# A change to a kernel

A Trainium2 kernel in Tile. Each change is traced through the code before it is run; then its result is given, and at the end why.

## The inputs

From the reference program:

~~~python
D_MODEL = 1024
BATCH = 1
SEQ = 1024
DEPTH = 1
DEC_BATCH = 1
DEC_SEQ = 32
PAST_LEN = 128
CHUNK = 64
N_PAST_CHUNKS = 8
ATT_HEADS = 8
ATT_HEAD_DIM = 64
ATT_WIDTH = ATT_HEADS * ATT_HEAD_DIM
MAX_REL = 256
REL_SIZE = MAX_REL + CHUNK
M_HEADS = 4
M_HEAD_DIM = 128
M_WIDTH = M_HEADS * M_HEAD_DIM
CONV_W = 4
D_FF = -(-8 * D_MODEL // (3 * 256)) * 256
IN_WIDTH = 3 * ATT_WIDTH + 4 * M_WIDTH + 2 * M_HEADS + 2 * D_MODEL
EPS = 1e-6
NEG = -1e30
kernel_name = 'hybrid_stream_bandattn_mlstm_step'
_drawn_inputs = setup_inputs
def setup_inputs(seed: int = 0) -> dict:
    key = jax.random.key(seed)
    ks = jax.random.split(key, 32)
    f32 = jnp.float32
    D = D_MODEL
    def nrm(k, shape, scale):
        return jax.random.normal(k, shape, f32) * scale
    pc = min(N_PAST_CHUNKS * CHUNK, PAST_LEN)
    b_if = jnp.concatenate([
        nrm(ks[14], (DEPTH, M_HEADS), 0.1),
        jnp.linspace(3.0, 6.0, M_HEADS, dtype=f32)[None, :] + nrm(ks[15], (DEPTH, M_HEADS), 0.1),
    ], axis=-1)
    return {
        'x_prompt': nrm(ks[0], (BATCH, SEQ, D), 1.0),
        'x_sample': nrm(ks[1], (DEC_BATCH, DEC_SEQ, D), 1.0),
        'cache_k': nrm(ks[2], (DEPTH, DEC_BATCH, pc, ATT_HEADS, ATT_HEAD_DIM), 1.0),
        'cache_v': nrm(ks[3], (DEPTH, DEC_BATCH, pc, ATT_HEADS, ATT_HEAD_DIM), 1.0),
        'state_conv': nrm(ks[4], (DEPTH, DEC_BATCH, CONV_W - 1, 2 * M_WIDTH), 1.0),
        'state_C': nrm(ks[5], (DEPTH, DEC_BATCH, M_HEADS, M_HEAD_DIM, M_HEAD_DIM), 1.0),
        'state_n': nrm(ks[6], (DEPTH, DEC_BATCH, M_HEADS, M_HEAD_DIM), 1.0),
        'state_m': nrm(ks[7], (DEPTH, DEC_BATCH, M_HEADS), 1.0),
        'c_prompt': nrm(ks[8], (BATCH, D), 1.0),
        'c_sample': nrm(ks[9], (DEC_BATCH, D), 1.0),
        'w_ada': nrm(ks[10], (DEPTH, D, 6 * D), 0.5 * D ** -0.5),
        'b_ada': nrm(ks[11], (DEPTH, 6 * D), 0.02),
        'g_mix': 1.0 + nrm(ks[12], (DEPTH, D), 0.02),
        'w_in': nrm(ks[13], (DEPTH, D, IN_WIDTH), D ** -0.5),
        'b_if': b_if,
        'conv_w': nrm(ks[16], (DEPTH, CONV_W, 2 * M_WIDTH), CONV_W ** -0.5),
        'conv_b': nrm(ks[17], (DEPTH, 2 * M_WIDTH), 0.02),
        'rel_bias': nrm(ks[18], (DEPTH, ATT_HEADS, REL_SIZE), 0.5),
        'mh_gain': 1.0 + nrm(ks[19], (DEPTH, M_WIDTH), 0.02),
        'w_br_att': nrm(ks[20], (DEPTH, ATT_WIDTH, D), ATT_WIDTH ** -0.5),
        'w_br_mlstm': nrm(ks[21], (DEPTH, M_WIDTH, D), M_WIDTH ** -0.5),
        'w_out': nrm(ks[22], (DEPTH, D, D), D ** -0.5),
        'g_ffn': 1.0 + nrm(ks[23], (DEPTH, D), 0.02),
        'w_gate_up': nrm(ks[24], (DEPTH, D, 2 * D_FF), D ** -0.5),
        'w_down': nrm(ks[25], (DEPTH, D_FF, D), D_FF ** -0.5),
        'g_final': 1.0 + nrm(ks[26], (D,), 0.02),
    }
def setup_inputs(seed=0):
    import zlib
    import numpy as np
    out = dict(_drawn_inputs(seed))
    spreads = {}
    factors = {'cache_k': 3.1, 'rel_bias': 4.908, 'mh_gain': 28.668, 'g_ffn': 8.0, 'g_final': 7.47}
    for name, (base, spread) in spreads.items():
        noise = np.random.default_rng([zlib.crc32(name.encode()), seed]).standard_normal(out[name].shape)
        drawn = base * np.exp(spread * noise) if base else spread * noise
        out[name] = jnp.asarray(drawn.astype(out[name].dtype))
    for name, factor in factors.items():
        out[name] = (out[name] * factor).astype(out[name].dtype)
    return out
~~~

## The kernel

This version passes the check below. Parts that the changes do not touch are left out, as marked.

~~~python
from contextlib import ExitStack
import concourse.bass as bass
import concourse.tile as tile
from concourse import mybir
from concourse.masks import make_identity
from concourse._compat import with_exitstack
F32 = mybir.dt.float32
F32R = mybir.dt.float32r
BF16 = mybir.dt.bfloat16
AF = mybir.ActivationFunctionType
ALU = mybir.AluOpType
ENG = mybir.EngineType
PSUM = bass.MemoryType.PSUM
DRAM = bass.MemoryType.DRAM
P = 128
D = 1024
S = 1024
TS = 32
T = S + TS
NT = 352
TILES = [(0, NT), (NT, 2 * NT), (2 * NT, 3 * NT)]
KD = D // P
# ... lines 23 to 31 left out
NB = 9
NC = NB * MH
QA, KA, VA, QM, KM, VM, OM, GT, GA, GM = 0, 512, 1024, 1536, 2048, 2560, 3072, 3584, 3592, 4616
R_ADA, R_GMIX, R_GFFN, R_GAIN, R_CW, R_CB, R_C = 0, 48, 56, 64, 68, 100, 108
# ... lines 36 to 111 left out
def hybrid_stream_step(
    ctx: ExitStack,
    tc: tile.TileContext,
    x_t, cache_k, cache_v, state_conv, state_C, state_n, state_m,
    params, c_rows, w_ada, w_mod, w_in, w_gt, b_if, rel, w_br_att, w_br_mlstm, w_out, w_gate_up, w_down, g_final, g_cols,
    y_rows, y_end, new_k_p, new_v_p, new_conv_p, new_C_p, new_n_p, new_m_p,
    new_k_s, new_v_s, new_conv_s, new_C_s, new_n_s, new_m_s,
    dbg=None,
):
    nc = tc.nc
    dbg = dbg or {}
    pe, act, dve, pool, sp = nc.tensor, nc.scalar, nc.vector, nc.gpsimd, nc.sync
    w_out, w_down = w_out[0], w_down[0]
    w_bra, w_brm, w_gu = w_br_att[0], w_br_mlstm[0], w_gate_up[0]
    cp = ctx.enter_context(tc.tile_pool(name="const", bufs=1))
    slots = ctx.enter_context(tc.tile_pool(name="slots", bufs=16))
    wraw = ctx.enter_context(tc.tile_pool(name="wraw", bufs=3))
    wsp = ctx.enter_context(tc.tile_pool(name="wsp", bufs=4))
    tmp = ctx.enter_context(tc.tile_pool(name="tmp", bufs=4))
    dr = ctx.enter_context(tc.tile_pool(name="scratch", bufs=1, space=DRAM))
    mm_cm = tc.tile_pool(name="mm", bufs=3, space=PSUM)
    mm = mm_cm.__enter__()
    ps_cm = tc.tile_pool(name="ps", bufs=1, space=PSUM)
    ps = ps_cm.__enter__()
    if "auto" not in dbg:
        ctx.enter_context(tc.manual_schedule(engines={ENG.PE, ENG.Activation, ENG.DVE, ENG.Pool}))
    uid = [0]
    def nm(s):
        uid[0] += 1
        return f"{s}_{uid[0]}"
    def slot(shape, dt=F32):
        return slots.tile(shape, dt, tag="s", name=nm("s"))
    def tmpt(shape=(P, T), dt=F32):
        return tmp.tile(list(shape), dt, tag="t", name=nm("t"))
    def mmt():
        return mm.tile([P, 512], F32, tag="mm", name=nm("mm"))
    def ps_s():
        return ps.tile([P, 1024], F32, tag="S", name=nm("psS"))
    def ps_t():
        return ps.tile([P, 1024], F32, tag="PT", name=nm("psT"))
    def ps_v():
        return ps.tile([P, 512], F32, tag="pv", name=nm("psV"))
    def f(ap):
        return ap.bitcast(F32)
    side = Side()
    W = Weights()
    ident = cp.tile([P, P], F32, name="ident")
    make_identity(nc, ident)
    ones = cp.tile([P, 2], F32, name="ones")
    pool.memset(ones, 1.0)
    mhalf = cp.tile([P, 16], F32, name="mhalf")
    pool.memset(mhalf, -0.5)
    roots = cp.tile([P, 2, NB], F32, name="roots")
    pool.memset(roots, 1.0)
    NR = R_C + 16
    cols = cp.tile([P, NR], F32, name="cols")
    act.dma_start(cols, params)
    crows = tmpt((2, D))
    act.dma_start(crows, c_rows)
    sil_d = dr.tile([2, D], F32, name="sil_d")
    csil = cp.tile([P, KD, 2], F32, name="csil")
    def bc2(ap):
        return ap.unsqueeze(1).to_broadcast([P, 2, KD])
    def bcast_cols(dst, col, widths, base):
        at, i = base, 0
        while i < len(widths):
            pt = mmt()
            o, start = 0, at
            while i < len(widths) and o + widths[i] <= 512:
                n = widths[i]
                pe.transpose(pt[:, o:o + n], col[:n, i:i + 1].to_broadcast([n, P]), ident[:n, :n])
                o += n
                i += 1
            act.activation(dst[:, start:start + o], pt[:, :o], AF.Copy)
            at += o
    xres = dr.tile([KD, P, T], F32, name="xres")
    xTp = [slot([P, 2, T]) for _ in range(KD // 2)]
    xTs = [xTp[j // 2][:, j % 2] for j in range(KD)]
    CUT = TILES[2][0]
    first_cols = (KA, VA, QA)
    first_ws = [wraw.tile([P, KD, P], F32, tag="wraw", name=nm("wraw")) for _ in first_cols]
# ... lines 193 to 225 stand in the diff
    acc = tmpt()
    def silu_cols():
        act.activation(csil, cols[:, R_C:R_C + 16].rearrange("p (c k) -> p k c", c=2), AF.Silu)
        dve.scalar_tensor_tensor(gb1, cols[:, R_ADA + 8:R_ADA + 16], 1.0, gm1, op0=ALU.add, op1=ALU.mult)
    def square_of(j, n):
        return sq2[:, j % 2, j // 2 % 3 * n:(j // 2 % 3 + 1) * n] if j else acc[:, :n]
    def square(j, n, lo, hi):
        act.activation(square_of(j, n), xTs[j][:, lo:hi], AF.Square)
    def add_square(j, n):
        dve.tensor_tensor(acc[:, :n], acc[:, :n], square_of(j, n), op=ALU.add)
    def square_sum(j, lo, hi):
        n = hi - lo
        o = sq2[:, j % 2, :n] if j else acc[:, :n]
        act.activation(o, xTs[j][:, lo:hi], AF.Square)
        if j:
            dve.tensor_tensor(acc[:, :n], acc[:, :n], o, op=ALU.add)
    def token_sums(a0, n, at, r):
        for i, a in enumerate(range(0, n, P)):
            b = min(a + P, n)
            pe.matmul(tok[:b - a, at + r * i:at + r * (i + 1)], acc[:, a:b], ones[:, 0:1].to_broadcast([P, r]),
                      start=(i == 0), stop=True, skip_group_check=True)
    def token_roots(t, n, at, r):
        x = roots[:, :, 3 * t:3 * t + 3]
        m = n - 2 * P
        p3 = tok[:, at:at + 3 * r].rearrange("p (i r) -> p i r", r=r)[:, :, 0]
        if m == P:
            dve.tensor_scalar(x[:, 0], p3, 1.0 / D, EPS, op0=ALU.mult, op1=ALU.add)
# ... lines 253 to 266 stand in the diff
        for c, a, b in col_segments(lo, hi):
            x = xTs[j][:, a:b]
            if c == 0:
                dve.scalar_tensor_tensor(x, x, s1[:, 0, j:j + 1], RB[:, a:b], op0=ALU.mult, op1=ALU.mult)
            else:
                pool.tensor_tensor(x, x, RB[:, a:b], op=ALU.mult)
    def high_h(j, lo, hi):
        if lo == 0:
            hs.append(slot([P, 2, T], F32R))
        for c, a, b in col_segments(lo, hi):
            x, h = xTs[j][:, a:b], hs[j][:, 0, a:b]
            if c == 0:
                act.activation(h, x, AF.Identity, bias=sh1[:, 0, j:j + 1])
            else:
                act.activation(x, x, AF.Identity, scale=s1[:, 1, j:j + 1], bias=sh1[:, 1, j:j + 1])
                act.activation(h, x, AF.Copy)
    def low_h(j, lo, hi):
        for c, a, b in col_segments(lo, hi):
            x, o, h = xTs[j][:, a:b], hs[j][:, 1, a:b], f(hs[j][:, 0, a:b])
            if c == 0:
                dve.scalar_tensor_tensor(o, x, sh1[:, 0, j:j + 1], h, op0=ALU.add, op1=ALU.subtract)
            else:
                pool.tensor_tensor(o, x, h, op=ALU.subtract)
    def wsplit_tile():
        return wsp.tile([P, 2, 4, P], F32R, tag="wsp", name=nm("wsp"))
    def split_to(dst, src, eng=dve):
        act.activation(dst[:, 0], src, AF.Copy)
        eng.tensor_tensor(dst[:, 1], src, f(dst[:, 0]), op=ALU.subtract)
    def weight(parts, nk, uses=3, home=None):
        def load():
            raw = wraw.tile([P, KD, P], F32, tag="wraw", name=nm("wraw"))
            k = 0
            for src in parts:
                if len(src.shape) == 3:
                    n = src.shape[1]
                    sp.dma_start(raw[:, k:k + n], src)
                else:
                    n = src.shape[0] // P
                    sp.dma_start(raw[:, k:k + n], src.rearrange("(k p) c -> p k c", p=P))
                k += n
            return raw
        def split(raw):
            if home is slots:
                t = slot([P, 2, KD, P], F32R)
                wt = [t[:, :, :4], t[:, :, 4:]]
            else:
                wt = [wsplit_tile() for _ in range(0, nk, 4)]
            for i, t in enumerate(wt):
                n = min(4, nk - 4 * i)
                split_to(t[:, :, :n], raw[:, 4 * i:4 * i + n], pool if (W.done or home is slots) and not hm_n[1] else dve)
            return wt
        return [load, split, uses, None, 0 if home is slots else -(-nk // 4)]
    def unit(w, w0, xt, lo, hi, last=True):
        wt = W.use(w)
        pt = mmt()
        n = len(xt)
        for k in range(n):
            for q, (a, b) in enumerate(PASSES):
                pe.matmul(pt[:, :hi - lo], wt[(w0 + k) // 4][:, a, (w0 + k) % 4], xt[k][:, b, lo:hi],
                          start=(k == 0 and q == 0), stop=(k == n - 1 and q == 2))
            if k % 2 == 0 and k:
                side.flush(1)
            if k % 2 == 1:
                side.tick()
        if last:
            W.used(w)
        return pt[:, :hi - lo]
    first = {}
    def first_high(i, half):
        w, raw = W.blocks[i], first_ws[i]
        if half == 0:
            if i < 2:
                w[3] = [wsplit_tile(), wsplit_tile()]
            else:
                t = slot([P, 2, KD, P], F32R)
                w[3] = [t[:, :, :4], t[:, :, 4:]]
        act.activation(w[3][half][:, 0], raw[:, 4 * half:4 * half + 4], AF.Copy)
    def first_low(i, half):
        hi, lo = (W.blocks[i][3][half][:, x] for x in (0, 1))
        dve.tensor_tensor(lo, first_ws[i][:, 4 * half:4 * half + 4], f(hi), op=ALU.subtract)
    def first_units(put_k, put_v, put_q):
        early, late = TILES[:2], TILES[2]
        act.activation(silu1, ones, AF.Silu)
# ... lines 350 to 388 stand in the diff
            (a, b), (lo, hi) = PASSES[q], TILES[t]
            out = last[i] if t == 2 else pts[i][t]
            pe.matmul(out[:, :hi - lo], W.blocks[i][3][k // 4][:, a, k % 4], hs[k][:, b, lo:hi],
                      start=(k == 0 and q == 0), stop=(k == KD - 1 and q == 2))
        def products(k, q):
            for i in range(3):
                for t in range(2):
                    product(k, i, q, t)
        def late_h(k):
            if 0 <= k < KD:
                scaled_x(k, *late)
            if 0 <= k - 1 < KD:
                high_h(k - 1, *late)
            if 0 <= k - 2 < KD:
                low_h(k - 2, *late)
        for t in range(2):
# ... lines 405 to 411 stand in the diff
        products(0, 1)
        scaled_x(2, 0, CUT)
        low_h(1, 0, CUT)
        high_h(2, 0, CUT)
        ada_done(7, psS)
        products(0, 2)
        for k in range(1, KD):
            products(k, 0)
            if k == 1:
                for j in range(4):
                    square(j, NT, *late)
            if k + 2 < KD:
                scaled_x(k + 2, 0, CUT)
            if k + 1 < KD:
                low_h(k + 1, 0, CUT)
            if k + 2 < KD:
                high_h(k + 2, 0, CUT)
            if k == 1:
                for j in range(4, 6):
                    square(j, NT, *late)
                for j in range(1, 4):
                    add_square(j, NT)
                first_high(0, 1)
                first_low(0, 1)
            if k == 2:
                for j in range(6, KD):
                    square(j, NT, *late)
                for i in range(1, 3):
                    first_high(i, 1)
                for j in range(4, KD):
                    add_square(j, NT)
                for i in range(1, 3):
                    first_low(i, 1)
            products(k, 1)
# ... lines 446 to 455 stand in the diff
                act.activation(RB[:, late[0]:late[1]], tok[:, :NT], AF.Copy)
            for i in {5: (0, 1, 2), 6: (3, 4), 7: (5, 6)}.get(k, ()):
                late_h(i)
            products(k, 2)
        for k in range(7, KD + 2):
            late_h(k)
        for i in range(2):
            put_k(*early[i], pts[0][i][:, :NT])
        for i in range(2):
            put_v(*early[i], pts[1][i][:, :NT])
        for i in range(2):
            put_q(*early[i], pts[2][i][:, :NT])
        for k in range(KD):
            for q in range(3):
                for i in range(2):
                    product(k, i, q, 2)
        for i in range(3):
            first[id(W.blocks[i])] = [None, None] + [p[:, :NT] for p in last[i:i + 1]]
        for w, n in zip(W.blocks, (3, 3, 2)):
            for _ in range(n):
                W.used(w)
    def units(w):
        done = first.get(id(w))
        for t, (lo, hi) in enumerate(TILES):
            if done is None or t >= len(done):
                yield lo, hi, unit(w, 0, hs, lo, hi)
            elif done[t] is not None:
                yield lo, hi, done[t]
    gp_cm = tc.tile_pool(name="gates", bufs=1)
    gp = gp_cm.__enter__()
    att_cm = tc.tile_pool(name="att", bufs=2)
    ap_ = att_cm.__enter__()
    ya_d = dr.tile([4, P, T], F32, name="ya_d")
    g_d = dr.tile([16, P, T], F32, name="g_d")
    m_d = dr.tile([NC, P], F32, name="m_d")
    def w_cols(c0, home=None):
        return weight([in_block(c0)], KD, 3, home)
    plan = []
    att_q, att_k, att_v, vst_t, kf_t, vf_t = {}, {}, {}, {}, {}, {}
    def k_block(hp):
        w = w_cols(KA + hp * P)
        kfs = []
        def put(lo, hi, pt):
            if lo == 0:
                att_k[hp] = slot([P, 2, T], F32R)
                kfs.append(ap_.tile([P, T - 512], F32, tag="kf", name=nm("kf"), bufs=1))
            kt, kf = att_k[hp], kfs[0]
            for hh, (u, v) in enumerate(ROWS):
                act.activation(kt[u, hh, lo:hi], pt[u], AF.Copy)
            a = max(lo, 512)
            if a < hi:
                act.activation(kf[:, a - 512:hi - 512], pt[:, a - lo:], AF.Copy)
            for hh, (u, v) in enumerate(ROWS):
                dve.tensor_tensor(kt[v, hh, lo:hi], pt[u], f(kt[u, hh, lo:hi]), op=ALU.subtract)
        def run():
            for lo, hi, pt in units(w):
                put(lo, hi, pt)
            kf = kfs[0]
            W.advance()
            sp.dma_start(new_k_p[hp], kf[:, :512])
            sp.dma_start(new_k_s[hp], kf[:, 512:])
            if hp:
                side.later += [lambda: None] * 3
        run.w = w
        run.put = put
        return run
    def sample_tail(src, out, hp):
        pt = mmt()
        pe.transpose(pt[:TS, :P], src, ident)
        stg = ap_.tile([TS, P], F32, tag="stgs", name=nm("stg"), bufs=1)
        dve.tensor_copy(stg, pt[:TS, :P])
        sp.dma_start(out[0, 0].rearrange("t h d -> t (h d)")[:, hp * P:(hp + 1) * P], stg)
        return stg
    def put_tokens(pt, out, hp):
        stg = ap_.tile([P, 4, P], F32, tag="stg", name=nm("stg"), bufs=1)
        act.activation(stg, pt.rearrange("p (i c) -> p i c", i=4), AF.Copy)
        act.dma_start(out[0, 0].rearrange("(i p) h d -> p i (h d)", p=P)[:, :, hp * P:(hp + 1) * P], stg)
    def v_block(hp):
        w = w_cols(VA + hp * P)
        vfs = []
# ... lines 536 to 561 left out
    def v_tail(hp, vf, g):
        if g == 0:
            att_v[hp] = slot([P, KD, 2, 2, DH], F32R)
        pt = mmt()
# ... lines 566 to 571 left out
    def v_sample(hp, vf):
        vst = vst_t[hp] = ap_.tile([TS, 2, 2, DH], F32R, tag="vst", name=nm("vst"))
        stg = sample_tail(vf[:, S:T], new_v_s, hp)
# ... lines 575 to 578 left out
    def q_block(hp):
        w = w_cols(QA + hp * P, None if hp else slots)
        def put(lo, hi, pt):
            if lo == 0:
                att_q[hp] = slot([P, 2, T], F32R)
                q_raw[hp] = tmpt()
                if hp == 0:
                    ada_load(0)
                    ql = slot([P, 2, T], F32R)
# ... lines 588 to 623 left out
    def cache_keys(ckv):
        t = slot([P, 2, 2, 512], F32R)
# ... lines 626 to 642 left out
    def attention(hp):
        kt, qt = att_k[hp], att_q[hp]
        ql = q_low[0]
        if hp:
            low_queries(hp, 0, T)
# ... lines 648 to 651 left out
        def scores(it):
# ... lines 653 to 674 left out
            else:
                n, w, ck = TS, P + TS, ckv_t[0]
                for o, b, keys in ((0, P, ck[:, hh, hp]), (P, w, kt[:, hh, S:T])):
                    for i, x in enumerate((qt, ql)):
                        pe.matmul(sc[:TS, o:b], x[:, hh, S:T], keys, start=(i == 0), stop=(i == 1))
# ... lines 680 to 766 left out
    def mlstm_setup():
# ... lines 768 to 771 left out
        sp.dma_start(bif, bass.AP(b_if.tensor, b_if.offset, [[0, P], [1, 8]]))
        pool.memset(vms[:, :, :, P:P + 1], 1.0)
    def vm_block(pr):
        wd = 256 + (8 if pr == 0 else 0)
        def load():
            raw = slot([P, KD, 264])
# ... lines 778 to 782 left out
        def split(raw):
            wh, wl = slot([P, KD, 264], F32R), slot([P, KD, 264], F32R)
# ... lines 785 to 791 left out
        def run():
            side.flush()
            vp = vm[pr] = slot([P, 8, 2, P + 1])
# ... lines 795 to 849 left out
        pt = mmt()
# ... lines 851 to 861 left out
        pt = mmt()
# ... lines 863 to 873 left out
        pt = mmt()
# ... lines 875 to 893 left out
        pt = mmt()
# ... lines 895 to 912 left out
        pt = mmt()
# ... lines 914 to 918 left out
    def conv_block(b):
        w = w_cols(QM + b * P)
        def run():
            h = b % MH
            if qk[h] is None:
                qk[h] = slot([P, 2, T])
# ... lines 925 to 936 left out
    def conv_tail(b, xin, dst):
        cuts = ((dst[:, 0:S], 0, S), (dst[:, S:T], S + 3, TS))
        for o, x0, n in cuts:
            act.activation(o, xin[:, x0:x0 + n], AF.Identity, bias=cols[:, R_CB + b:R_CB + b + 1],
                           scale=cols[:, R_CW + b:R_CW + b + 1])
# ... lines 942 to 944 left out
        for j in range(1, 4):
            for o, x0, n in cuts:
                dve.scalar_tensor_tensor(o, xin[:, x0 + j:x0 + j + n],
                                         cols[:, R_CW + 8 * j + b:R_CW + 8 * j + b + 1], o,
# ... lines 949 to 954 left out
    def mlstm(pr):
# ... lines 956 to 966 left out
        hT = slot([P, 2, T])
# ... lines 968 to 974 left out
        def first(i):
            n = P if i < 8 else TS
            t0 = i * P
# ... lines 978 to 980 left out
            sp.dma_start(mb, bass.AP(src.tensor, src.offset, [[0, P], [P, 2], [1, P]]))
            pa = ps_s()
            for hh in range(2):
                pe.matmul(pa[:n, hh * P:hh * P + n], qk[h0 + hh][:, 1, t0:t0 + n], qk[h0 + hh][:, 0, t0:t0 + n],
                          start=True, stop=True)
                pe.transpose(pa[:n, 512 + hh * P:512 + (hh + 1) * P], qk[h0 + hh][:, 1, t0:t0 + n], ident)
# ... lines 987 to 997 left out
            return pa, Wt, kw, n, t0
# ... lines 999 to 1001 left out
        def second(i, Wt, kw, n, t0):
# ... lines 1003 to 1009 left out
            for hh in range(2):
                pe.matmul(pn[:n, 512 + hh * 129:512 + (hh + 1) * 129], qk[h0 + hh][:, 0, t0:t0 + n], C[:, hh],
# ... lines 1012 to 1038 left out
            pool.tensor_tensor(dn[:n, 3], dn[:n, 2], mhalf[:n, 0:2], op=ALU.pow)
# ... lines 1040 to 1044 left out
        def third(num, n, t0):
# ... lines 1046 to 1048 left out
            for hh in range(2):
                act.activation(hT[:, hh, t0:t0 + n], pt[:, hh * P:hh * P + n], AF.Copy,
                               scale=cols[:, R_GAIN + h0 + hh:R_GAIN + h0 + hh + 1])
        a, b, c = {}, {}, {}
        for i in range(NB + 3):
# ... lines 1054 to 1058 left out
            if 0 <= i - 2 < NB:
                num, dn, n, t0 = b.pop(i - 2)
                scaled(num, dn, n)
                c[i - 2] = (num, n, t0)
            if i < NB:
                weigh(a[i][0], a[i][1], a[i][3])
            if 0 <= i - 1 < NB:
                _, Wt, kw, n, t0 = a.pop(i - 1)
                b[i - 1] = second(i - 1, Wt, kw, n, t0) + (n, t0)
# ... lines 1068 to 1070 left out
    amod2 = cp.tile([P, 4, 2, KD], F32, name="amod2")
    gt1, sh2, s2, gt2 = (amod2[:, i] for i in range(4))
    def ada_tile():
        return gp.tile([P, 512], F32, tag="wa", name=nm("wa"), bufs=2)
    ada_tiles = {}
    def ada_load(n):
        if n < 64:
            half, b = divmod(n, 32)
            wa = ada_tiles[n] = ada_tile()
            sp.dma_start(wa, w_mod[half, b])
    def ada_rest():
        junk = gp.tile([P, 512], BF16, tag="junk", name="junk", bufs=1)
        sums = gp.tile([P, 2, 4, 2, KD], F32, tag="sums", name="sums", bufs=1)
        for half in range(2):
            crow = tmpt((P, 2, 512))
            c0 = sil_d[:, half * 512:(half + 1) * 512]
            sp.dma_start(crow, bass.AP(c0.tensor, c0.offset, [[0, P], [D, 2], [1, 512]]))
            for _ in range(4):
                yield
            for b in range(32):
                wa = ada_tiles.pop(half * 32 + b)
                for c in range(2):
                    at = sums[:, half, b // KD, c, b % KD:b % KD + 1]
                    dve.tensor_tensor_reduce(junk, wa, crow[:, c], 1.0, 0.0, ALU.mult, ALU.add, at)
# ... lines 1095 to 1098 left out
        r0 = R_ADA + 2 * KD
        bias = cols[:, r0:r0 + 4 * KD].rearrange("p (v j) -> p v j", v=4)
# ... lines 1101 to 1103 left out
        dve.tensor_tensor(s2, s2, bc2(cols[:, R_GFFN:R_GFFN + KD]), op=ALU.mult)
# ... lines 1105 to 1107 left out
    def om_block(b):
        w = w_cols(OM + b * P)
        def run():
            if b % 2 == 0:
                om[b // 2] = slot([P, 2, T])
# ... lines 1113 to 1117 left out
    def branch_operands():
        for b in range(4):
# ... lines 1120 to 1122 left out
            y = slot([P, 2, T], F32R)
# ... lines 1124 to 1130 left out
        for b in range(4):
            raw = tmpt()
            sp.dma_start(raw, ya_d[b])
            y = slot([P, 2, T], F32R)
# ... lines 1135 to 1179 left out
    for _, blocks, _, _ in segs:
        for run in blocks:
            W.add(run.w)
    class Seven:
        def __init__(self, src):
# ... lines 1185 to 1203 left out
            def block(src, names=(), ld=lambda: None):
                def split(_):
# ... lines 1206 to 1220 left out
    class Fifteen:
# ... lines 1222 to 1255 left out
        def block(self, dst, x=None, op=None, y=None, loads=()):
# ... lines 1257 to 1269 left out
            def split(_):
# ... lines 1271 to 1276 left out
    def last_blocks(src):
# ... lines 1278 to 1288 left out
        return [[load if i == 0 else lambda: None, lambda _, i=i: split(i), 2, None, 1] for i in range(3)]
# ... lines 1290 to 1328 left out
    for i, (before, blocks, gen, steps) in enumerate(segs):
# ... lines 1330 to 1346 left out
    def x2_tile(dt=F32):
        return x2p.tile([P, 2, T], dt, tag="x2", name=nm("x2"), bufs=4)
    xq = [x2_tile() for _ in range(4)]
# ... lines 1350 to 1358 left out
    for j in range(KD):
# ... lines 1360 to 1362 left out
        sp.dma_start(x2[j], x_t[j])
        mg = slot([P, 2, T], F32R)
# ... lines 1365 to 1379 left out
    def statistics(lo, hi):
        subs = [(a, min(a + P, hi)) for a in range(lo, hi, P)]
        pt = ps_v()
# ... lines 1383 to 1389 left out
        for n in sorted({b - a for a, b in subs}):
            ns = [i for i, (a, b) in enumerate(subs) if b - a == n]
            dve.tensor_scalar(rs[:n, 0, ns[0]:ns[-1] + 1], pt[:n, ns[0]:ns[-1] + 1], 1.0 / D, EPS,
                              op0=ALU.mult, op1=ALU.add)
        pool.tensor_tensor(rs[:, 1], rs[:, 0], mhalf[:, :4], op=ALU.pow)
        return rs, [b - a for a, b in subs]
    def second_norm(tiles):
        todo, known = [], {}
        for i, (lo, hi) in enumerate(tiles):
            if i == 0:
                yield
                known[lo] = statistics(lo, hi)
                for _ in range(5):
# ... lines 1403 to 1406 left out
            for j in range(KD):
                if len(h2) <= j:
                    h2.append(slot([P, 2, T], F32R))
# ... lines 1410 to 1430 left out
    a_d = dr.tile([NF, P, T], F32, name="a_d")
    thirds = [slice(lo, hi) for lo, hi in TILES]
    FORMS = [[None] * 4 for _ in range(15)]
# ... lines 1434 to 1436 left out
    def pipelined(items):
        last = []
        for sums, dst, src in items:
            for eng, o, x, op, y in sums:
                eng.tensor_tensor(o, x, y, op=op)
            last.append((dst, src))
            yield from parts_of(last)
        for _ in range(2):
            last.append((None, None))
            yield from parts_of(last)
    def parts_of(last):
        if last[-2:-1] and last[-2][0] is not None:
            dst, src = last[-2]
            act.activation(dst[:, 0], src, AF.Copy)
        if last[-3:-2] and last[-3][0] is not None:
            dst, src = last[-3]
# ... lines 1453 to 1456 left out
    def early_forms():
# ... lines 1458 to 1460 left out
        def form(r, p, i, *sums):
            while i >= len(room) or room[i] is None:
                t, n = slot([P, 2, T], F32R), i - i % 3
# ... lines 1464 to 1515 left out
    def up_unit(fb, t, sl, at):
        lo, hi = t
        pu = unit(w_f[fb][1], 0, h2, lo, hi)
        dve.tensor_tensor(at[:, lo:hi], pu, sl, op=ALU.mult)
# ... lines 1520 to 1555 left out
    for fb in range(2, NPLAIN):
        at = tmpt()
        for t in (TILES[1], TILES[2], TILES[0]):
# ... lines 1559 to 1561 left out
            up_unit(fb, t, gate_unit(fb, t), at)
        sp.dma_start(a_d[fb], at)
# ... lines 1564 to 1591 left out
    def fifteen_products(x, rows, done, beside):
        first = set()
        left = [(i, n) for ps in PARTS.values() for i, n, _ in ps]
# ... lines 1595 to 1618 left out
    def hk_row():
        return hk_pool[0].tile([P, T], F32, tag="row", name=nm("row"))
# ... lines 1621 to 1637 left out
    def late_steps(r):
        if r == LATE[0]:
            side.drain(job)
        for _ in range(2):
            if job in side.jobs:
                side.step(job)
    for i in range(0, len(fifteen), 2):
# ... lines 1645 to 1647 left out
        def run(x, rows):
            fifteen_products(x, [y for _, _, y in rows], lambda i, n: rows[i][0].complete(*rows[i][1:], n), late_steps)
# ... lines 1650 to 1657 left out
    xq = [x2_tile() for _ in range(4)]
# ... lines 1659 to 1661 left out
    FIRST = BEFORE + 3 * KD
# ... lines 1663 to 1667 left out
    operands = [{n: [None] * 4 for n in NAMES} for _ in range(NSEVEN)]
# ... lines 1669 to 1676 left out
    def plan_group(g, fetch_at, sums_at, work_at, behind=()):
# ... lines 1678 to 1682 left out
        def subtract(dst, x, y, at=work_at):
            steps.append((at, 1, lambda: dve.tensor_tensor(block(*dst), block(*x), block(*y), op=ALU.subtract)))
# ... lines 1685 to 1699 left out
    def plan():
# ... lines 1701 to 1710 left out
        at = FIRST + 28
        raws = {}
        def fetch(k):
# ... lines 1714 to 1716 left out
            steps.append((at, 0, run))
        def split(k):
# ... lines 1719 to 1722 left out
            steps.append((max(need, at + (2 if k < 14 else 28)), 1, run))
        for k in range(NF + 2):
# ... lines 1725 to 1728 left out
            if k % 2 == 1 and k < 2 * KD:
                fetch_step(at + 8, x2[k // 2], xres[k // 2])
# ... lines 1731 to 1738 left out
    at = tmpt()
    for c in range(2):
# ... lines 1741 to 1758 left out
        last = third_tile()
        act.activation(last, x, AF.Copy)
        dve.tensor_tensor(last, last, y, op=ALU.subtract)
        outs.append(last)
        for t, o in zip(thirds, outs):
            if c == 0:
                act.activation(at[:, t], o, AF.Silu)
            else:
                dve.tensor_tensor(at[:, t], o, at[:, t], op=ALU.mult)
    sp.dma_start(a_d[NF - 1], at)
    cs = []
    for _ in range(3):
        t = slot([P, 3, cut])
# ... lines 1772 to 1808 left out
    last = None
    for g in range(NSEVEN):
        for j in range(4):
            last = seven_down(seven_d[g][j], g, cs[j], cs[j + 4], last)
    last()
    class End:
        def __init__(self):
            self.cuts = [(a, min(a + P, T)) for a in range(cut, T, P)]
            self.py = [(bank(512), bank(512)) for _ in self.cuts]
            self.st = sl_pool[0].tile([P, 4, 3], F32, tag="est", name=nm("est"), bufs=1)
            pool.memset(self.st, 1.0)
            self.ys = [tmpt((P, D)) for _ in self.cuts]
        def take(self, j0, j1, part):
            for i, (a, b) in enumerate(self.cuts):
# ... lines 1823 to 1826 left out
                act.activation(self.ys[i][:n, j0 * P:j1 * P], py[:n, (j0 - 4 * h) * P:(j1 - 4 * h) * P], AF.Square,
                               scale=D ** -0.5, accum_out=self.st[:n, part, i:i + 1])
# ... lines 1829 to 1836 left out
        def last(self):
            self.take(KD - 1, KD, 2)
            st = self.st
            for i in range(3):
                pool.tensor_tensor(st[:, 0, i:i + 1], st[:, 0, i:i + 1], st[:, 2, i:i + 1], op=ALU.add)
                pool.tensor_tensor(st[:, 3, i:i + 1], st[:, 0, i:i + 1], mhalf[:, 0:1], op=ALU.pow)
            for i, (y, py, (a, b)) in enumerate(zip(self.ys, self.py, self.cuts)):
# ... lines 1844 to 1846 left out
                for eng, cs in ((act, slice(0, 512)), (sp, slice(512, D))):
                    eng.dma_start(y_end[a - cut:b - cut, cs], y[:n, cs])
    def finish_some():
# ... lines 1850 to 1863 left out
        pt = bank(8)
        rs = sl_pool[0].tile([P, 2, 8], F32, tag="fst", name=nm("fst"), bufs=1)
        dve.memset(rs[:, 0], 1.0)
        subs = [(a, min(a + P, cut)) for a in range(0, cut, P)]
        whole = cut // P
        for i, (a, b) in enumerate(subs):
            pe.matmul(pt[:b - a, i:i + 1], known[:, a:b], ones[:, 0:1], start=True, stop=True)
        for n, u, v in ((P, 0, whole), (cut - whole * P, whole, len(subs))):
            dve.tensor_scalar(rs[:n, 0, u:v], pt[:n, u:v], 1.0 / D, EPS, op0=ALU.mult, op1=ALU.add)
        pool.tensor_tensor(rs[:, 1, :6], rs[:, 0, :6], mhalf[:, :6], op=ALU.pow)
        yield
        yield
        bcast_cols(rb, rs[:, 1], [b - a for a, b in subs], 0)
        yield
        for j in range(KD):
            x = x2[j][:, :cut]
            dve.scalar_tensor_tensor(x, x, gcols[:, j:j + 1], rb[:, :cut], op0=ALU.mult, op1=ALU.mult)
            sp.dma_start(y_rows[j], x)
            yield
    gB = tmpt((P, D))
    sp.dma_start(gB, bass.AP(g_final.tensor, g_final.offset, [[0, P], [1, D]]))
    gcols = sl_pool[0].tile([P, KD], F32, tag="gcols", name="gcols", bufs=1)
    sp.dma_start(gcols, g_cols)
    job = side.start(finish_some(), 28, 80)
    for j in range(KD):
        if j == KD - 1:
            side.drain(job)
            end = End()
        acc = bank()
        for w, (k0, k1) in zip(w_d1[j], chunks):
            wt = W.use(w)
            for k in range(k0, k1):
                while steps and (min(k + 4, NF - 1), 2) not in piece_of:
                    steps.pop(0)[2]()
                for q, (u, v) in enumerate(PASSES):
                    pe.matmul(acc, wt[(k - k0) // 4][:, u, (k - k0) % 4], piece_of[k, 2][:, v],
                              start=(k == 0 and q == 0), stop=(k == NF - 1 and q == 2))
                if k % 2 == 1:
                    side.tick()
            W.used(w)
            if j == KD - 1 and k0 == 0:
                end.ahead()
        while steps:
            steps.pop(0)[2]()
        for c, a, b in col_segments(cut, T):
            dve.scalar_tensor_tensor(x2[j][:, a:b], acc[:, a - cut:b - cut], gt2[:, c, j:j + 1], x2[j][:, a:b],
                                     op0=ALU.mult, op1=ALU.add)
    end.last()
    close_sl()
    pb_cm.__exit__(None, None, None)
    mm_cm.__exit__(None, None, None)
_PARAMS = ["b_ada", "g_mix", "g_ffn", "mh_gain", "conv_w", "conv_b", "c_prompt", "c_sample"]
_INS = ["x", "cache_k", "cache_v", "state_conv", "state_C", "state_n", "state_m",
        "params", "c_rows", "w_ada", "w_mod", "w_in", "w_gt", "b_if", "rel_bias",
        "w_br_att", "w_br_mlstm", "w_out", "w_gate_up", "w_down", "g_final", "g_cols"]
_V = (1, 1, 512, H, DH)
_OUTS = [(KD, P, 2 * NT), (NT, D), (4, P, 512), _V, (P, 3, KD), (1, 1, MH, P, P), (1, 1, MH, P), (1, 1, MH),
         (4, P, TS), (1, 1, TS, H, DH), (P, 3, KD), (1, 1, MH, P, P), (1, 1, MH, P), (1, 1, MH)]
def kernel(**inputs):
    import numpy as _np
    import concourse.bacc as _bacc
    import concourse.tile as _tile
    from concourse import mybir as _mybir
    from concourse.bass_utils import run_bass_kernel_spmd as _run
    nc = _bacc.Bacc("TRN2", target_bir_lowering=False, num_devices=1, dynamic_dma_scratch_size=1024)
    arrays, args = {}, []
    for name in _INS:
        if name == "params":
            a = _np.concatenate([_np.asarray(inputs[n]).reshape(-1, P) for n in _PARAMS]).T
        elif name == "c_rows":
            a = _np.concatenate([_np.asarray(inputs["c_prompt"]), _np.asarray(inputs["c_sample"])])
        elif name == "w_mod":
            a = _np.asarray(inputs["w_ada"])[0, :, 2 * D:].reshape(2, 512, 4 * KD, P).transpose(0, 2, 3, 1)
        elif name == "w_in":
            a = _np.asarray(inputs["w_in"])[0].reshape(KD, P, -1)
            a = _np.concatenate([a[:, :, :GT], a[:, :, GA:]], axis=2).reshape(KD, P, 44, P).transpose(2, 1, 0, 3)
        elif name == "w_gt":
            a = _np.asarray(inputs["w_in"])[0, :, GT:GA].reshape(KD, P, 8).transpose(1, 0, 2)
        elif name == "g_cols":
            a = _np.asarray(inputs["g_final"]).reshape(KD, P).T
        elif name == "x":
            a = _np.concatenate([_np.asarray(inputs[n])[0] for n in ("x_prompt", "x_sample")])
# ... lines 1946 to 1952 stand in the diff
            a = _np.pad(a[0][:, ::-1], ((0, 0), (383, 64)), mode="edge")
            a = a[:, 127 - _np.arange(P)[:, None] + _np.arange(WIN)]
        if name == "cache_k":
            a = a.reshape(P, 4, P).transpose(2, 1, 0).reshape(P, 512)
        if name == "state_conv":
            a = a.reshape(24, P).T
        a = _np.ascontiguousarray(a)
        arrays[f"in_{name}_dram"] = a
        args.append(nc.dram_tensor(f"in_{name}_dram", a.shape, _mybir.dt.from_np(a.dtype), kind="ExternalInput").ap())
    for i, shape in enumerate(_OUTS):
        args.append(nc.dram_tensor(f"out_{i}_dram", shape, F32, kind="ExternalOutput").ap())
    with _tile.TileContext(nc) as tc:
        hybrid_stream_step(tc, *args)
    r = _run(nc, [arrays], core_ids=[0])
    outs = [r.results[0][f"out_{i}_dram"] for i in range(len(_OUTS))]
    for i in (2, 8):
        outs[i] = _np.ascontiguousarray(outs[i].transpose(2, 0, 1)).reshape(1, 1, -1, H, DH)
    for i in (4, 10):
        outs[i] = _np.ascontiguousarray(outs[i].transpose(1, 2, 0)).reshape(1, 1, 3, D)
    rows, end = outs[:2]
    y = _np.concatenate([rows.reshape(D, 2 * NT).T, end])
    outs[:2] = [_np.ascontiguousarray(y[None, :S]), _np.ascontiguousarray(y[None, S:])]
    return tuple(outs)
~~~

## The check

Each version is built for the chip and then run in the instruction-level simulator with its race detector on. The run must end, and the outputs must be finite and agree with the reference within bounds. A version can fail by a data race, a semaphore race, a deadlock, NaN or inf, wrong values, a read of memory that it has not written, or a refusal by the build. The simulator fills memory that was never written with NaN and refuses most reads of bytes that still belong to an earlier tile. Tile gives a tile its slot at its first write; tiles of one tag take their slots in the order in which the code first writes them, while other ready work may be reordered; a deadlock over slots is found when the kernel is built.

## Change 1, to the kernel above

~~~diff
--- before.py
+++ after.py
@@ -193,33 +193,37 @@
     was = []
     def in_block(c):
         return w_in[(c - GA) // P + 28 if c >= GA else c // P]
-    def load_ada():
-        j = len(was)
-        wa = slot([P, 2, D])
-        for i in range(2):
-            sp.dma_start(wa[:, i], w_ada[i, j])
-        was.append(wa)
+    def load_ada(n):
+        j, i = divmod(n, 2)
+        if i == 0:
+            was.append(slot([P, 2, D]))
+        sp.dma_start(was[j][:, i], w_ada[i, j])
+    def load_x(j):
+        sp.dma_start(xTs[j][:, :CUT], x_t[j][:, :CUT])
     def load_first(half):
         for raw, c in zip(first_ws, first_cols):
             sp.dma_start(raw[:, 4 * half:4 * half + 4], in_block(c)[:, 4 * half:4 * half + 4])
     sq2 = slot([P, 2, T])
-    for _ in range(5):
-        load_ada()
-    for j in range(KD):
-        if j == 5:
-            load_ada()
-        sp.dma_start(xTs[j][:, :CUT], x_t[j][:, :CUT])
-    load_ada()
+    x_behind = {1: 0, 2: 1, 4: 2, 5: 3, 7: 4, 8: 5, 9: 6, 10: 7}
+    for n in range(13):
+        load_ada(n)
+        if n in x_behind:
+            load_x(x_behind[n])
     load_first(0)
-    load_ada()
+    load_ada(13)
+    load_ada(14)
     for i, xp in enumerate(xTp):
         sp.dma_start(xp[:, :, CUT:], x_t[2 * i:2 * i + 2].rearrange("n p t -> p n t")[:, :, CUT:])
     load_first(1)
+    silb = slot([P, 2, D])
+    sp.dma_start(silb, bass.AP(sil_d.tensor, sil_d.offset, [[0, P], [D, 2], [1, D]]))
+    load_ada(15)
     RB = tmpt()
     gb1 = cp.tile([P, KD], F32, name="gb1")
     silu1 = cp.tile([P, 2], F32, name="silu1")
     sh1 = cp.tile([P, 2, KD], F32, name="sh1")
     s1 = cp.tile([P, 2, KD], F32, name="s1")
+    shs = cp.tile([P, 2], F32, name="shs")
     gm1 = cols[:, R_GMIX:R_GMIX + KD]
     psA, psH, psS = ps_t(), ps_v(), ps_s()
     tok = psS[:, 512:]
@@ -253,14 +257,22 @@
         else:
             dve.tensor_scalar(x[:, 0, :2], p3[:, :2], 1.0 / D, EPS, op0=ALU.mult, op1=ALU.add)
             dve.tensor_scalar(x[:m, 0, 2:], p3[:m, 2:], 1.0 / D, EPS, op0=ALU.mult, op1=ALU.add)
-        pool.tensor_tensor(x[:, 1], x[:, 0], mhalf[:, :3], op=ALU.pow)
+    def powers(t0, t1):
+        x = roots[:, :, 3 * t0:3 * t1]
+        pool.tensor_tensor(x[:, 1], x[:, 0], mhalf[:, :3 * (t1 - t0)], op=ALU.pow)
     def ada_sums(j, part, pt):
         for k in range(KD):
             pe.matmul(pt[:, part * P:part * P + P].rearrange("p (r c) -> p r c", c=2),
                       was[j][:, part, k * P:(k + 1) * P], csil[:, k].unsqueeze(1).to_broadcast([P, DH, 2]),
                       start=(k == 0), stop=(k == KD - 1), skip_group_check=True)
+    def shift_sum(j, c):
+        at = shs[:, c:c + 1]
+        dve.tensor_tensor_reduce(was[j][:, 0], was[j][:, 1], silb[:, c], 1.0, 0.0, ALU.mult, ALU.add, at)
+        dve.tensor_tensor(sh1[:, c, j:j + 1], at, cols[:, R_ADA + j:R_ADA + j + 1], op=ALU.add)
     def ada_done(j, pt):
         act.activation(s1[:, :, j], pt[:, :2], AF.Identity, scale=gm1[:, j:j + 1], bias=gb1[:, j:j + 1])
+        if j == KD - 1:
+            return
         act.activation(sh1[:, :, j], pt[:, P:P + 2], AF.Identity, bias=cols[:, R_ADA + j:R_ADA + j + 1])
     hs = []
     def scaled_x(j, lo, hi):
@@ -350,39 +362,35 @@
         silu_cols()
         act.activation(crows, crows, AF.Silu)
         act.dma_start(sil_d, crows)
+        squares = ((0,), (1,), (2, 3), (4,), (5, 6), (7,))
         for j in range(6):
             pt = mmt()
             ada_sums(j, 0, pt)
             ada_sums(j, 1, pt)
-            if j < 3:
-                ada_done(j, pt)
-            else:
-                n = {3: 2, 4: 6, 5: KD}[j]
-                for i in range({3: 0, 4: 2, 5: 6}[j], n):
-                    square_sum(i, 0, CUT)
-                ada_done(j, pt)
+            for i in squares[j]:
+                square_sum(i, 0, CUT)
+            ada_done(j, pt)
         token_sums(0, CUT, 0, DH)
         groups = [(0, 3 * P), (3 * P, CUT)]
         for i, (lo, hi) in enumerate(groups):
             token_roots(i, hi - lo, 3 * DH * i, DH)
+        powers(0, 2)
         pt = mmt()
         def spread(i):
             lo, hi = groups[i]
             bcast_cols(RB, roots[:, 1, 3 * i:3 * i + 3], [min(P, hi - a) for a in range(lo, hi, P)], lo)
         ada_sums(6, 0, pt)
-        first_high(0, 0)
-        first_high(1, 0)
+        for i in range(3):
+            first_high(i, 0)
+        for i in range(3):
+            first_low(i, 0)
         spread(0)
         spread(1)
-        scaled_x(0, *early[0])
-        scaled_x(0, *early[1])
-        first_high(2, 0)
-        high_h(0, *early[0])
-        high_h(0, *early[1])
         ada_sums(6, 1, pt)
+        for t in range(2):
+            scaled_x(0, *early[t])
+            high_h(0, *early[t])
         ada_done(6, pt)
-        for i in range(3):
-            first_low(i, 0)
         pts = [[mmt(), mmt()], [psA[:, :512], psA[:, 512:]], [mmt(), psH]]
         last = [psS[:, :512], tok]
         def product(k, i, q, t):
@@ -405,7 +413,6 @@
             for i in range(3):
                 product(0, i, 0, t)
         ada_sums(7, 0, psS)
-        ada_sums(7, 1, psS)
         scaled_x(1, 0, CUT)
         low_h(0, 0, CUT)
         high_h(1, 0, CUT)
@@ -446,10 +453,13 @@
             if k == 3:
                 token_sums(late[0], NT, NT, 32)
                 token_roots(2, NT, NT, 32)
+                powers(2, 3)
                 W.loaded = W.split_n = 3
                 W.load(6)
                 early_loads.append(cache_loads())
                 early_loads.extend(rel_bias_tile(h) for h in range(2))
+            if k in (3, 4):
+                shift_sum(7, k - 3)
             if k == 4:
                 for i, n in enumerate((P, P, NT - 2 * P)):
                     pe.transpose(tok[:, i * P:i * P + n], roots[:n, 1, 6 + i:7 + i].to_broadcast([n, P]), ident[:n, :n])
@@ -1946,7 +1956,9 @@
             a = a.T.reshape(KD, P, T)
         elif name == "w_ada":
             a = _np.asarray(inputs["w_ada"])[0, :, :2 * D].reshape(KD, P, 2, KD, P)
-            a = a.transpose(2, 3, 1, 0, 4)[::-1].reshape(2, KD, P, D)
+            last = a[:, :, 0, -1].reshape(D, P).T
+            a = a.transpose(2, 3, 1, 0, 4)[::-1].reshape(2, KD, P, D).copy()
+            a[1, -1] = last
         else:
             a = _np.asarray(inputs[name])
         if name == "rel_bias":
~~~

### Trace

1. The hunks in order.
 - Loads: `load_ada(n)` writes half `n % 2` of `was[n // 2]`, 16 halves in all. `x_behind` interleaves the `xTs` loads. `silb = slot([P, 2, D])` (tag `s`, 16 slots) is filled by a DMA from the DRAM tile `sil_d`. `shs` is a new `[P, 2]` const tile.
 - `token_roots` loses its `pow`, and `powers(t0, t1)` takes it over. `shift_sum(j, c)` is new. `ada_done` returns early for j = 7.
 - `first_units`: a `squares` table, `powers(0, 2)`, and `first_high`, `first_low`, `scaled_x` and `high_h` moved.
 - `ada_sums(7, 1, psS)` is gone.
 - k = 3 gains `powers(2, 3)`; k = 3 and 4 gain `shift_sum(7, k - 3)`.
 - Host: `a[1, -1]` of `w_ada` is replaced by `last`.

2. Load indices. n = 0: j = 0, i = 0, a slot is appended and `w_ada[0, 0]` loaded. n = 1: half 1 of `was[0]`, then `load_x(0)`. n = 7: half 1 of `was[3]`, then x 4. n = 10: x 7. n = 12: half 0 of `was[6]`. Afterwards 13, 14 and 15 follow. All 16 halves and x 0..7 are written, each once. `xs` columns from `CUT` on still come from the `xp[:, :, CUT:]` DMAs. Closed.

3. Host data. `a` is viewed as (k, p, part, j, c), and `w_ada[:, :2D]` has part 0 = shift, since after `[::-1]` index 1 is part 0 and `ada_done` takes `sh1` from part 1. `a[:, :, 0, -1].reshape(D, P).T` is [c, input row], shape (128, 1024), equal to `a[1, -1]`. `last` is formed before `a` is rebound, and `.copy()` makes the assignment safe. So `was[7][:, 1]` has output feature c on partitions and the contraction along the free dimension. That matches `shift_sum`: the sum over 1024 of `was[7][:, 1] * silb[:, c]`, plus bias column `R_ADA + 7`. Closed.

4. Arithmetic of `shift_sum`. The junk output is `was[7][:, 0]`, last read by `ada_sums(7, 0, psS)` earlier in program order, so the overwrite is an ordinary WAR between PE and DVE, which Tile tracks. Inputs are SBUF fp32 starting at partition 0, the same quadrant, so the held/hang rule of the Trainium skill's VectorE page is not engaged. `shs` is written by the first instruction and read by the second. The Trainium skill says a same-engine read-after-write needs a semaphore; Tile generates all semaphores, so the pair is tracked. `sh1[:, :, 7]` is first read by `high_h(7)`, issued at k = 5 (k + 2 = 7), after both sums at k = 3 and 4. Closed.

5. Slots. At setup: `xTp` 4, `was` 8, `silb` 1; `sq2` makes 14. `first_high(2, 0)` takes 15 and `hs[0]` 16. `hs[1]` needs `was[0]`, last read in `ada_sums(0, 1, pt)`, well before. At k = 3: `xTp` 4, `sq2`, the split weight, `hs` 0..5, `was[7]`, `silb` = 14. At k = 4 `sq2` is finished (its last reads are `add_square` at k = 2) and `hs[6]` enters: 14 again. What `cache_loads` and `rel_bias_tile` take is left out, so the total beyond 14 cannot be formed. At most two slots remain before a wait, and the DVE sums that release `was[7]` and `silb` do not read `hs[6]`. No failure is shown here.

6. Who writes `sil_d` before `silb` reads it? The tile is made by `sil_d = dr.tile([2, D], F32, name="sil_d")`. The only printed write is `act.dma_start(sil_d, crows)`, which follows `act.activation(crows, crows, AF.Silu)`. Both stand inside `def first_units(put_k, put_v, put_q):`, after `silu_cols()`. The new read is
 `sp.dma_start(silb, bass.AP(sil_d.tensor, sil_d.offset, [[0, P], [D, 2], [1, D]]))`
 and it stands at the level of the function body, among the setup loads, above the very definition of `first_units`. That function's body can be traced only when it is called, so later than the setup.
 Could an unseen line write `sil_d` earlier? Between its creation and the read every line is printed (`csil`, the helpers `bc2` and `bcast_cols`, `xres`, `xTp`, `first_ws`, then the hunk), and none writes it. The tile did not exist before.

7. Could Tile still order the read behind the write? Dependencies come from the access history in traced order. When the read is traced, the history of `sil_d` is empty, so there is no RAW edge. When the write is traced later it gets a WAR edge behind the read. The ordering therefore runs the wrong way on every schedule: the DMA into `silb` completes before `sil_d` receives its first byte. Even if the hand-built AP were not matched to the tile, nothing would make the SP DMA wait for `crows`, its SiLU and the store. The existing reader in `ada_rest` builds the same kind of AP, but its generator runs after `first_units`, so it does not show the fault.
 The bytes read are DRAM scratch never written, which the simulator holds as NaN. Where the read itself is not refused, the NaN enters `silb`, then `shs`, then `sh1[:, :, 7]` and `hs[7]`, and so every product.

8. Remaining places. `powers(0, 2)` covers `roots[:, :, 0:6]` against `mhalf[:, :6]`; rows not written by `token_roots` hold 1.0 from the memset. `powers(2, 3)` covers 6:9, width 3, ahead of the k = 4 transposes. `squares` names 0..7 once each, and `square_sum(0)` initialises `acc` first. `sq2[:, j % 2]` reuse is ordered by tracked WAR.

9. PSUM in the reordered block: `pt` for block 6 is one `mm` buffer, and `spread(0)`, `spread(1)` take the other two of three. Neither waits for `pt`. `ada_done(6, pt)` then frees it before `pts` asks for three. `ada_done(7, psS)` reads only `pt[:, :2]`, written by `ada_sums(7, 0, psS)`; the unwritten part-1 columns are skipped by the early return.

10. `scaled_x(0, *early[t])` then `high_h(0, *early[t])`: at t = 0 lo is 0 and `hs[0]` is appended, at t = 1 (352, 704) it is only filled. `first_low(i, 0)` follows `first_high(i, 0)` for i = 0..2. All tracked.

11. Weighing. The one fault found is certain on every schedule: `silb` is loaded from `sil_d` before anything has stored there. It is met at the DMA itself, ahead of the NaN it would spread. The slot count at k = 3 is only an open margin, and a build refusal of the early read is a lesser possibility. The forecast is a read of memory never written.

Verdict before the run: it reads memory that it has not written, or goes out of bounds (chance of passing: 4 in 100).

### Result

The version produced NaN or inf.

~~~text
NonfiniteError: sil_d_95 has 262144 nan elements, 100%
~~~

## Trying a fix

Steps 6 and 7 found this fault. The message's `sil_d_95` is their DRAM tile `sil_d`, and its 262144 NaN elements are the 128 * 2 * 1024 that the load into `silb` reads, 100% of them, ahead of the store. A repair must trace that load behind `act.dma_start(sil_d, crows)`.

~~~diff
--- before.py
+++ after.py
@@ -217,5 +217,4 @@
     load_first(1)
     silb = slot([P, 2, D])
-    sp.dma_start(silb, bass.AP(sil_d.tensor, sil_d.offset, [[0, P], [D, 2], [1, D]]))
     load_ada(15)
     RB = tmpt()
@@ -363,4 +362,5 @@
         act.activation(crows, crows, AF.Silu)
         act.dma_start(sil_d, crows)
+        sp.dma_start(silb, bass.AP(sil_d.tensor, sil_d.offset, [[0, P], [D, 2], [1, D]]))
         squares = ((0,), (1,), (2, 3), (4,), (5, 6), (7,))
         for j in range(6):
~~~

Traced after the store, the load gets a read-after-write edge and finds all of `sil_d` written, long before `shift_sum` at k = 3. In printed code `silb` still takes its slot after `was` and before `first_high(2, 0)`, so the count of 14 is unchanged. The risks left are slots taken in left-out lines, a dependency missed through the hand-built address, and a fault that the NaN hid. The form used by `ada_rest` makes the second unlikely. Chance of passing: 80 in 100.

The patched version passed the check.

The run confirms the cause and that the slot order builds; the patched version was not run on a chip. It cures the fault: the load of `silb` gains the one dependency it needs, and `load_ada(15)` stays in the setup. Only the early issue of that load is given up, and it was itself the fault. The other printed reader of `sil_d`, in `ada_rest`, needs no mending by this run.

## Why change 1 failed

Tile takes its dependencies from the accesses already traced, so a read of DRAM scratch is ordered only behind a store traced before it. Nothing protected this broadcast before the change, since it did not exist: block 7's shift came from `ada_sums(7, 1, psS)`, whose operand `csil` is computed from `cols` and never passes through `sil_d`.

A chip would be harmed too (not run). By the code the read precedes the only printed store, so `silb` would hold whatever bytes the scratch had, and `shift_sum` would give wrong values in `sh1[:, :, 7]` with no error likely. The Trainium skill's DMA page requires the reading DMA to wait on the writing DMA's semaphore.

The trace in hindsight. The forecast was right in its cause; the check reported the unwritten read as NaN at `sil_d`, which is the result class that the verdict did not name. Steps 6 and 7 decided it and hold: the one places the store in `first_units`, the other gives the direction of the edge. The message settles step 7's open point, because the values were flagged at the source, with neither `shs` nor `hs[7]` named. Step 5's total beyond 14 slots rested on the left-out bodies of `cache_loads` and `rel_bias_tile`. The patched version keeps `silb` and `was[7]` live until the sums at k = 3 and 4 and builds, so that doubt closes for its order. Step 7's remark that the `ada_rest` reader runs after `first_units` also rested on left-out lines; the passing run bears it out.

To carry over. When a change adds or hoists a read of a tile, in DRAM scratch or on chip, find where the write that it needs is traced, including when the function holding that write is called, because Tile orders a read only behind writes already traced.
